# A change to a kernel

A Trainium2 kernel in raw Bass. Each change is traced through the code before it is run; then its result is given, and at the end why.

## The inputs

From the reference program:

~~~python
D_MODEL = 1024
BATCH = 1
SEQ = 256
DEPTH = 2
EPS = 1e-6
GRID_W = 64
D_MIX = D_MODEL
HEAD_DIM = 64
ATT_HEADS = (D_MIX // 2) // HEAD_DIM
ATT_KV_HEADS = 2
ATT_GROUP = ATT_HEADS // ATT_KV_HEADS
ATT_WIDTH = ATT_HEADS * HEAD_DIM
KV_WIDTH = ATT_KV_HEADS * HEAD_DIM
ATT_SCALE = HEAD_DIM ** -0.5
Q_BLOCK = 128
ROPE_THETA = 10000.0
ROPE_AXIS_DIM = HEAD_DIM // 2
HGRN_WIDTH = D_MIX // 4
HGRN_DK = 64
HGRN_DV = 64
HGRN_HEADS = HGRN_WIDTH // HGRN_DV
HGRN_CHUNK = 16
CONV_WIDTH = D_MIX - ATT_WIDTH - HGRN_WIDTH
CONV_KERNEL = 31
CONV_PAD = (CONV_KERNEL - 1) // 2
D_FF = 4 * D_MODEL
IN_COLS = ATT_WIDTH + 2 * KV_WIDTH + 5 * HGRN_WIDTH + 2 * CONV_WIDTH
N_A_LAYERS = DEPTH // 2
N_B_LAYERS = DEPTH - N_A_LAYERS
DN_ALPHA = (2.0 * DEPTH) ** 0.25
DN_BETA = (8.0 * DEPTH) ** -0.25
LN_EPS = 1e-5
HEAD_NORM_EPS = 1e-6
MIX_WIDTH = D_MODEL
MEM_LEN = 256
MEM_HEADS = 4
MEM_HEAD_DIM = D_MODEL // 16
MEM_WIDTH = MEM_HEADS * MEM_HEAD_DIM
GLA_HEADS = 4
GLA_GATE_RANK = 16
def setup_inputs(seed=0):
    out = dict(first_inputs(seed))
    for name, value in second_inputs(seed + 1).items():
        if name != "x":
            out[name + "_2"] = value
    return out
def setup_inputs(seed=0):
    import zlib
    import numpy as np
    out = dict(_drawn_inputs(seed))
    spreads = {}
    factors = {'q_norm': 5.952,
     'k_norm': 6.797,
     'conv_ln_b': 4.442,
     'a_b_gate_2': 8.0,
     'a_norm_g_2': 21.918}
    for name, (base, spread) in spreads.items():
        noise = np.random.default_rng([zlib.crc32(name.encode()), seed]).standard_normal(out[name].shape)
        drawn = base * np.exp(spread * noise) if base else spread * noise
        out[name] = jnp.asarray(drawn.astype(out[name].dtype))
    for name, factor in factors.items():
        out[name] = (out[name] * factor).astype(out[name].dtype)
    return out
~~~

## The kernel

This version passes the check below. Parts that the changes do not touch are left out, as marked.

~~~python
from contextlib import ExitStack
import numpy as np
import concourse.bass as bass
from concourse import mybir
F32 = mybir.dt.float32
BF16 = mybir.dt.bfloat16
F32R = mybir.dt.float32r
I32 = mybir.dt.int32
U32 = mybir.dt.uint32
ALU = mybir.AluOpType
ACT = mybir.ActivationFunctionType
AX = mybir.AxisListType
P = 128
LOW = 128
TOK = 256
# ... lines 16 to 18 left out
DEPTH = 2
HP = 2048
SLOTS = 4
HEAD = 64
EPS = 1e-6
LN_EPS = 1e-5
# ... lines 25 to 33 stand in the diff
MEM_H = 4
SLOT_H = 6
GROUPS = 3
DN_ALPHA = (2.0 * DEPTH) ** 0.25
# ... lines 38 to 59 left out
N_IN, N_OUT, N_UP, N_DOWN = 10, 4, 16, 16
# ... lines 61 to 64 left out
HP_FIRST = [0, N_FIRST[0]]
HP_SHARED = sum(N_FIRST) + N_SECOND[0]
HP_SECOND = [sum(N_FIRST), HP_SHARED + N_SHARED]
HP_DENSE = [HP_SECOND[l] + N_MIX2[l] + N_OUT2[l] + N_WQ for l in range(DEPTH)]
# ... lines 69 to 83 left out
N_CONST = _c
# ... lines 85 to 91 left out
class Steps:
    def __init__(self, eng, own):
        self.eng, self.own, self.count = eng, own, {}
    def mark(self, ins, s=None, n=1):
        s = self.own if s is None else s
        self.count[s.name] = self.count.get(s.name, 0) + n
        ins.then_inc(s, n)
        return self.count[s.name]
# ... lines 100 to 106 stand in the diff
        def sem(name):
            if name not in sems:
                sems[name] = ctx.enter_context(nc.semaphore(name))
            return sems[name]
        cursor = [(nc.sbuf_base + 63) // 64 * 64]
        end = nc.sbuf_usable_end // 64 * 64
        def at(name, shape, dt=F32, off=None):
            size = int(np.prod(shape[1:])) * (2 if dt == BF16 else 4)
            o = cursor[0] if off is None else off
            if off is None:
                cursor[0] += (size + 63) // 64 * 64
            assert o + size <= end, (name, o + size, end)
            return nc.alloc_sbuf_tensor_at(name, list(shape), dt, offset=o)
# ... lines 120 to 123 left out
        XH = at("xh", [P, KT, TOK], F32R)
        XL = at("xl", [P, KT, TOK], F32R)
        cursor[0] += 128
        cst0 = cursor[0]
        CST = at("cst", [P, N_CONST])
        SMALL = at("small", [P, 112])
# ... lines 130 to 142 left out
        GT = at("gt", [P, 2 * TOK])
        AC = at("ac", [P, 2 * TOK])
        EG = at("eg", [P, 2 * TOK])
        UP = at("up", [P, 2, TOK + 2 * CONV_PAD])
        W = at("w", [P, 2 * TOK])
        XX = at("xx", [P, 2, 2 * TOK])
# ... lines 149 to 154 stand in the diff
        QK = at("qk", [P, 5, TOK])
        VA = at("va", [P, TT, P])
        r1 = cursor[0]
        QK2 = at("qk2", [P, 5, TOK])
# ... lines 159 to 174 left out
        def in_line(i):
            for l in range(DEPTH):
                h0, s0, d0 = HP_FIRST[l], HP_SECOND[l], HP_DENSE[l]
# ... lines 178 to 188 left out
        def cst(name):
            a, b = CONST[name]
            return CST[:, a:b]
        def par(l, name, i=0, n=1):
            c = PAR[name][0] + i
            return PR[:, l, c:c + n]
        def flat(t):
            return t.rearrange("p a b -> p (a b)")
        def halves(t, m):
            return t.rearrange("p (b s m) -> p b s m", s=2, m=m)
        cursor[0] = mix0
# ... lines 200 to 231 left out
        cursor[0] = both
# ... lines 233 to 243 left out
        cursor[0] = topk0
# ... lines 245 to 256 left out
        cursor[0] = cd0 + 16384
# ... lines 258 to 276 left out
        cursor[0] = x0 + AHEAD * slot
# ... lines 278 to 282 left out
        cursor[0] = hot0
# ... lines 284 to 288 left out
        PS = [ctx.enter_context(nc.psum_tensor(f"lin{i}", [P, 512], F32)) for i in range(4)]
        M = [ctx.enter_context(nc.psum_tensor(f"m{i}", [P, 512], F32)) for i in range(4)]
# ... lines 291 to 304 left out
        def evicted(eng, i, it=0):
# ... lines 306 to 310 left out
        def _(sp):
            sp.dma_start(X[:], x_in.rearrange("(t p) d -> p t d", p=P)).then_inc(sem("x_loaded"), 16)
            for i in range(SLOTS):
                if i == 1:
                    sp.wait_ge(sem("x_loaded"), 16)
                sp.dma_start(RAW[:, i, :], stream[i]).then_inc(raw_loaded[i], 16)
            rounds = N_HP // SLOTS
            with sp.Fori(1, rounds) as g:
                for i in range(SLOTS):
                    sp.wait_ge(lo_ready, g * SLOTS + (i + 1 - SLOTS))
                    sp.dma_start(RAW[:, i, :], stream[g * SLOTS + i]).then_inc(raw_loaded[i], 16)
            for i in range(SLOTS * rounds, N_HP):
                sp.wait_ge(lo_ready, i + 1 - SLOTS)
                sp.dma_start(RAW[:, i % SLOTS, :], stream[i]).then_inc(raw_loaded[i % SLOTS], 16)
# ... lines 325 to 327 left out
        def eight_heads_act(act, a, l, extra, between):
            def exps(n):
                g = 8 * l + n
                c = 16 + 8 * (n % 4)
                act.wait_ge(sem("nb_ready"), g + 1)
                if n >= 3:
                    act.wait_ge(sem("pt_done"), g - 2)
                for qt in range(2):
                    ins = act.activation(PM[:, n % 3, qt, :], SB[n % 3][:, 256 * qt:256 * qt + 256], ACT.Exp, scale=HEAD ** -0.5,
                                         bias=SMALL[:, c + 2 + qt:c + 3 + qt], accum_out=SMALL[:, c + 4 + qt:c + 5 + qt])
                a.mark(ins, sem("exp_ready"))
            def out_(n):
                act.wait_ge(sem("pv_done"), 8 * l + n + 1)
                o = 64 * (n // 4)
# ... lines 342 to 347 stand in the diff
                if n >= 2:
                    act.wait_ge(sem("pv_done"), g - 1)
                a.mark(act.activation(flat(PT[:, n % 2, :, :]), TB2[n % 2][:], ACT.Copy), sem("pt_ready"))
                if n + 2 < 8:
                    exps(n + 2)
                extra(n)
                if n >= 1:
                    out_(n - 1)
                between(n)
            out_(7)
            act.wait_ge(sem("o_ready"), 8 * l + 8)
        def attention_act(act, a, g0, heads, scale, dst, part, PM=PM, PT=PT, between=lambda n: None, panel=lambda n: None):
            def tail(n):
                g = g0 + n
                act.wait_ge(sem("pt_done"), g + 1)
                a.mark(act.activation(flat(PT[:, g % 2, :, :]), M[2][:], ACT.Copy), sem("pt_ready"))
# ... lines 364 to 366 left out
                a.mark(act.activation(dst(n), M[3][o:o + 64, 0:256], ACT.Copy), sem("o_ready"))
            for n in range(heads):
# ... lines 369 to 373 left out
                for qt in range(2):
                    ins = act.activation(PM[:, g % 2, qt, :], M[g % 2][:, 256 * qt:256 * qt + 256], ACT.Exp,
                                         scale=scale, bias=SMALL[:, c + 2 + qt:c + 3 + qt], accum_out=SMALL[:, c + 4 + qt:c + 5 + qt])
# ... lines 377 to 385 left out
        def _(act):
            a = Steps(act, sem("act_step"))
            nxt = [0]
            def hi(i, it=0):
# ... lines 390 to 392 left out
                act.activation(HI[i % SLOTS][:], RAW[:, i % SLOTS, :], ACT.Copy).then_inc(hi_ready, 1)
# ... lines 394 to 406 left out
            def rstd(out_, in_, n, eps, signal=None):
                a.step(act.activation(out_, in_, ACT.Ln, scale=1.0 / n, bias=eps))
                a.step(act.activation(out_, out_, ACT.Exp, scale=-0.5), signal)
            def sigmoid(t, signal):
                a.step(act.activation(t, t, ACT.Ln, bias=1.0))
                a.mark(act.activation(t, t, ACT.Exp, scale=-1.0), signal)
            def rms_rows(junk):
                for tt in range(TT):
                    a.step(act.activation(junk[:, tt, :], X[:, tt, :], ACT.Square, accum_out=SMALL[:, tt:tt + 1]))
                rstd(SMALL[:, 2:4], SMALL[:, 0:2], D, EPS, sem("row_rstd"))
            act.dma_start(CST[:], const_in).then_inc(sem("cst_loaded"), 16)
            act.dma_start(LBS[:], lb_in).then_inc(sem("cst_loaded"), 16)
            act.dma_start(PR[:], par_in.rearrange("l p n -> p l n")).then_inc(sem("cst_loaded"), 16)
            act.preload_act_table_set("natural_log_exp_and_others")
            act.wait_ge(sem("lb_shifted"), 1)
            a.step(act.activation(LBS[:, 0:8], LBS[:, 0:8], ACT.Exp), sem("lb_exp"))
            def mem_evict(g):
                i = HP_MEM[g]
                act.wait_ge(hp_used, i + 1)
                act.activation(KVM[g][:], PS[i % 4][:], ACT.Copy).then_inc(bank_free[i % 4], 1)
# ... lines 427 to 429 left out
            for l in range(DEPTH):
                h0 = HP_FIRST[l]
# ... lines 432 to 438 left out
                else:
                    hi_to(h0 + 3)
                    act.wait_ge(hp_used, h0)
                xh_evict(2 * l, lambda k: par(l, "norm_mix", k))
                if l == 0:
# ... lines 444 to 460 stand in the diff
                    act.wait_ge(sem("qss_done"), 3 * l + j + 1)
                    rstd(flat(QK3[:])[:, 512 * j:512 * j + n], M[2][:, 0:n], HEAD, EPS, sem("qrs_ready"))
# ... lines 463 to 468 stand in the diff
                        if l > 0:
                            act.wait_ge(sem("kvm_stored"), 32)
                        act.activation(QK[:, 4, :], b[:, 0:256], ACT.Copy)
                        ins = act.activation(flat(VA[:]), b[:, 256:512], ACT.Copy)
                    elif u in (2, 3, 8):
                        ins = act.activation(EG[:] if u == 8 else E[:, u - 2, :], b[:], ACT.Exp, scale=-1.0)
                    elif u in (5, 6):
                        ins = act.activation(flat(QK[:, 2 * u - 10:2 * u - 8, :]), b[:], ACT.Copy)
                    else:
                        ins = act.activation({0: flat(VR[:]), 1: Q[:], 7: AC[:], 9: GT[:]}[u], b[:], ACT.Copy)
                    ins.then_inc(bank_free[i % 4], 1)
# ... lines 480 to 487 stand in the diff
                    if u == 8:
# ... lines 489 to 510 stand in the diff
                        rstd(XX[:, 1, 0:256], PS[1][:, 256:512], 256, EPS, sem("crs_ready"))
                    elif n == 5:
                        act.wait_ge(sem("cy_ready"), l + 1)
                        a.step(act.activation(EG[:], AC[:], ACT.Exp, scale=-1.0))
                        sigmoid(EG[:], sem("ceg_ready"))
# ... lines 516 to 522 stand in the diff
                        act.wait_ge(sem("mt_done"), kp + 1)
                        a.mark(act.activation(flat(MEMH[:, 2 * kp:2 * kp + 2, :]), M[kp][:], ACT.Copy), sem("memh_ready"))
                h1 = h0 + N_IN + N_OUT + 1
# ... lines 526 to 533 left out
                with act.Fori(0, N_UP // 4) as it:
                    for u in range(4):
# ... lines 536 to 538 left out
                        act.activation(RB[:, u % 2, :], PS[(h1 + u) % 4][:], ACT.Relu).then_inc(bank_free[(h1 + u) % 4], 1)
# ... lines 540 to 544 left out
            for l in range(DEPTH):
# ... lines 546 to 580 left out
                if l == 0:
# ... lines 582 to 595 left out
                    a.step(act.activation(BL[k96], B[k96].rearrange("p h (n c) -> p (h n) c", c=GLA_C)[:, :, GLA_C - 1], ACT.Exp, scale=1.0 / 16), sem("gexp_ready"))
                    mixing_panel(5)
                    mixing_panel(6)
                    for j in range(2):
                        act.wait_ge(sem("gmask_ready"), j + 2)
                        a.mark(act.activation(AT0[:, 2 * j:2 * j + 2, P:TOK], M[j][:].rearrange("p (h q) -> p h q", h=2)[:, :, P:TOK], ACT.Copy), sem("gcross_ready"))
                    mixing_panel(7)
                    for j, bank in enumerate((3, 0, 1, 2)):
                        tt, c = j // 2, 2 * GLA_V * (j % 2)
                        act.wait_ge(sem("gval_done"), j + 1)
                        a.mark(act.activation(GO[:, tt, c:c + 2 * GLA_V], M[bank][:, 0:2 * GLA_V], ACT.Copy), sem("go_ready"))
# ... lines 607 to 620 left out
                    def turned(n):
                        act.wait_ge(sem("pt_done"), 16 + n + 1)
                        a.mark(act.activation(flat(PT2[:, n % 2, :, :]), M[2][:], ACT.Copy), sem("pt_ready"))
                    def head_out(n):
                        act.wait_ge(sem("pv_done"), 16 + n + 1)
                        o = 64 * (n % 2)
                        a.mark(act.activation(MIX2[o:o + 64, 6 + n // 2, :], M[3][o:o + 64, 0:256], ACT.Copy), sem("o_ready"))
                    def gate(j):
                        evicted(act, s0 + 8 + j)
                        sigmoid(RG[:, :, 256 * j:256 * j + 256], sem("rsig_ready"))
# ... lines 631 to 634 left out
                    rstd(SMALL[:, 48:56], SMALL[:, 48:56], GLA_V, EPS, sem("grs_ready"))
# ... lines 636 to 801 left out
        def eight_heads_dve(dve, v, l, between):
            scale = HEAD ** -0.5
# ... lines 804 to 825 left out
        def attention_dve(dve, v, g0, heads, scale, PM=PM, between=lambda n: None):
# ... lines 827 to 847 left out
        def _(dve):
# ... lines 849 to 853 left out
            def lo_to(n):
                while nxt[0] < min(n, N_HP):
                    lo(nxt[0])
                    nxt[0] += 1
# ... lines 858 to 873 left out
            def residual(h):
                for u in range(4):
# ... lines 876 to 880 left out
                    dve.tensor_tensor(xv, xv, PS[(h + u) % 4][:], ALU.add).then_inc(bank_free[(h + u) % 4], 1)
# ... lines 882 to 898 left out
            dve.memset(UP[:], 0.0).then_inc(sem("hid_ready"), 2)
            for l in range(DEPTH):
                h0 = HP_FIRST[l]
# ... lines 902 to 920 left out
                v.mark(dve.tensor_tensor(ACC[:], KS[:, 0, :], KS[:, 1, :], ALU.add), sem("ksum_ready"))
                lo_to(h0 + 7)
                def step(st):
                    dve.wait_ge(sem("hsc_done"), 2 * (STEPS * l + st + 1))
                    if st == 1:
                        dve.wait_ge(sem("lev_loaded"), 16)
                    if st >= 2:
                        dve.wait_ge(sem("hval_done"), 2 * (STEPS * l + st - 1))
                    for j in range(2):
                        sc, ss = M[j][:], SS[:, st % 2, j, :]
                        if st == 0:
                            ins = dve.tensor_tensor(ss.rearrange("p (h i) -> p h i", i=P), sc.rearrange("p (h i) -> p h i", i=P),
                                                    cst("ident").unsqueeze(1).to_broadcast([P, 4, P]), ALU.mult)
                        elif st <= LEVELS:
                            ins = dve.tensor_tensor(ss.rearrange("p (d h i) -> p d h i", d=2, i=64), sc.rearrange("p (d h i) -> p d h i", d=2, i=64),
                                                    LEV[:, st - 1, :, :].unsqueeze(2).to_broadcast([P, 2, 4, 64]), ALU.mult)
                        else:
                            ins = dve.tensor_copy(ss, sc)
                        v.mark(ins, sem("hsm_ready"))
                    if not 1 <= st <= LEVELS:
                        return
                    n = st - 1
                    m, blocks = 1 << n, 2 * TOK >> st
                    for d in range(2):
                        tot = F[:, d, :] if n == 0 else TOT[(n - 1) % 2][:, d, 0:2 * TOK >> n]
                        tot = tot.rearrange("p (b s) -> p b s", s=2)
                        dve.wait_ge(sem("qs_ready"), 2 * ((LEVELS + 1) * l + n) + d + 1)
                        if st < LEVELS:
                            v.mark(dve.tensor_tensor(TOT[n % 2][:, d, 0:blocks], tot[:, :, 0], tot[:, :, 1], ALU.mult))
                        for t, side in ((KS, d), (QS, 1 - d)):
                            x = halves(t[:, d, :], m)[:, :, side, :]
                            ins = dve.tensor_tensor(x, x, tot[:, :, 1 - side].unsqueeze(2).to_broadcast([P, blocks, m]), ALU.mult)
                        v.mark(ins, sem("qs_ready"))
                after = {0: h0 + 8, 2: h0 + 9, 3: h0 + 10, 5: h0 + 11, 7: h0 + 12}
                for st in range(STEPS):
# ... lines 956 to 958 left out
                    if st == 4:
                        for i in (4, 5, 6):
                            evicted(dve, h0 + i)
                        v.mark(dve.tensor_tensor(flat(QK2[:]), flat(QK[:]), flat(QK[:]), ALU.mult), sem("qsq_ready"))
# ... lines 963 to 966 left out
                v.step(dve.tensor_tensor(UP[:, :, CONV_PAD:CONV_PAD + TOK], AC[:].rearrange("p (a t) -> p a t", a=2),
                                         EG[:].rearrange("p (a t) -> p a t", a=2), ALU.mult), sem("up_ready"))
                dve.wait_ge(sem("qrs_ready"), 3 * l + 3)
                v.mark(dve.scalar_tensor_tensor(out=flat(QK2[:, 0:4, :]), in0=flat(QK[:, 0:4, :]), scalar=par(l, "qg"), in1=flat(QK3[:, 0:4, :]),
# ... lines 971 to 991 stand in the diff
                        for ht in range(2):
                            c = slice(256 * ht, 256 * ht + 256)
                            v.step(dve.scalar_tensor_tensor(out=ACC[:, c], in0=ACC[:, c], scalar=par(l, "ng", ht), in1=TB[:, c],
# ... lines 995 to 1005 stand in the diff
                            c = slice(256 * ct, 256 * ct + 256)
                            v.step(dve.scalar_tensor_tensor(out=W[:, c], in0=PS[1][:, 0:256], scalar=-1.0 / 256, in1=AC[:, c], op0=ALU.mult, op1=ALU.add))
                            v.step(dve.tensor_tensor(EG[:, c], W[:, c], W[:, c], ALU.mult), sem("csq_ready"))
                    elif n == 5:
# ... lines 1010 to 1019 left out
                    elif n == 6:
                        dve.wait_ge(sem("ceg_ready"), l + 1)
# ... lines 1022 to 1028 stand in the diff
                    for kp in range(4):
                        dve.wait_ge(sem("memh_ready"), kp + 1)
                        m = slice(2 * kp, 2 * kp + 2)
# ... lines 1032 to 1084 left out
            for l in range(DEPTH):
# ... lines 1086 to 1088 left out
                if l == 0:
# ... lines 1090 to 1101 left out
                    v.step(dve.tensor_tensor(KE[k96].rearrange("p h (n c) -> p (h n) c", c=GLA_C),
                                             bc[:, :, GLA_C - 1].unsqueeze(2).to_broadcast([GLA_K, 16, GLA_C]), bc, ALU.subtract), sem("cum_ready"))
# ... lines 1104 to 1126 left out
                    def head_max(n):
# ... lines 1128 to 1130 left out
                        v.step(dve.tensor_scalar(SMALL[:, c + 2:c + 4], SMALL[:, c:c + 2], -HEAD ** -0.5, None, ALU.mult), sem("nb_ready"))
# ... lines 1132 to 1259 left out
                v.step(dve.tensor_tensor(GX[:], BS[:], BS[:, :, 0:1].to_broadcast([P, TT * PH, TOPK]), ALU.subtract), sem("gx_shifted"))
# ... lines 1261 to 1289 left out
                v.step(dve.tensor_tensor(SEL[:, 2].rearrange("p t (h k) -> p (t h) k", k=TOPK), GX[:],
                                         GSUM[:].unsqueeze(2).to_broadcast([P, TT * PH, TOPK]), ALU.mult), sem("sel_ready"))
# ... lines 1292 to 1294 left out
                def one_hots(k):
# ... lines 1296 to 1299 left out
                    dve.tensor_tensor(oa[:], cst("iota").unsqueeze(1).to_broadcast([P, UNIT, KEYS]),
                                      PB[:, 0, t:t + UNIT].unsqueeze(2).to_broadcast([P, UNIT, KEYS]), ALU.is_equal).then_inc(sem("oa_ready"), 1)
# ... lines 1302 to 1360 left out
        def _(pool):
            pool.wait_ge(sem("x_loaded"), 16)
# ... lines 1363 to 1370 stand in the diff
                    else:
                        pool.wait_ge(sem("tap_added"), n)
                        ins = pool.tensor_tensor(sums, sums, tap_product(i), ALU.add)
                    ins.then_inc(sem("tap_added"), 1)
            pool.wait_ge(sem("hval_done"), 2 * STEPS)
            pool.dma_start(MEMR[:], mem_in.rearrange("(t p) d -> p t d", p=P)).then_inc(sem("memr_loaded"), 16)
# ... lines 1377 to 1408 left out
        def _(pe):
# ... lines 1410 to 1425 left out
            def hp_wait(i, it=0, bank=True):
# ... lines 1427 to 1429 left out
            def half(i, modes, it=0, hh=XH, hl=XL, k0=0, first=True, last=True, between=lambda c: None, inst=None):
                hp_wait(i, it, first)
                def operand(start, k):
                    if inst is not None and start and k % 2 == 0:
                        pe.wait_ge(sem("xl_ready"), 4 * inst + k // 2 + 1)
                s, b = i % SLOTS, PS[i % 4]
                wh, wl = (t.rearrange("p (k n) -> p k n", k=KT) for t in (HI[s][:], low_part(i)))
                if modes == "rr":
                    for tt in range(TT):
                        if tt == 1:
                            between(0)
                        for k in range(KT):
                            operand(tt == 0, k)
                            ins = three(b[:, 256 * tt:256 * tt + 256], hh[:, k0 + k, P * tt:P * tt + P], hl[:, k0 + k, P * tt:P * tt + P],
                                        wh[:, k, :], wl[:, k, :], first and k == 0 and (last or tt == 0), last and k == KT - 1, skip_group_check=not (first and last))
                else:
                    for c, mode in enumerate(modes):
                        if c == 1:
                            between(0)
                        n = slice(P * c, P * c + P)
                        if mode == "c":
                            for k in range(KT):
                                operand(c == 0, k)
                                ins = three(b[:, 256 * c:256 * c + 256], wh[:, k, n], wl[:, k, n], hh[:, k, :], hl[:, k, :], k == 0, k == KT - 1)
                        else:
                            for tt in range(TT):
                                for k in range(KT):
                                    ins = three(b[:, 256 * c + P * tt:256 * c + P * tt + P], hh[:, k, P * tt:P * tt + P], hl[:, k, P * tt:P * tt + P],
                                                wh[:, k, n], wl[:, k, n], k == 0, k == KT - 1)
                ins.then_inc(hp_used, 1)
                between(1)
# ... lines 1461 to 1507 left out
            for l in range(DEPTH):
                h0 = HP_FIRST[l]
# ... lines 1510 to 1512 left out
                def products(st):
                    if st == 0:
                        pe.wait_ge(sem("ksum_ready"), l + 1)
                    else:
                        pe.wait_ge(sem("qs_ready"), 2 * ((LEVELS + 1) * l + st))
                        pe.wait_ge(sem("hsm_ready"), 2 * (STEPS * l + st))
                    last = [None, None]
                    for d in range(2):
                        for ht in range(2):
                            for tt in range(TT):
                                for j in range(2):
                                    o, c = slice(64 * j, 64 * j + 64), 256 * ht
                                    to = M[j][:, 256 * d + P * ht:256 * d + P * ht + P]
                                    if 1 <= st <= LEVELS:
                                        m, t = 1 << (st - 1), slice(c + P * tt, c + P * tt + P)
                                        last[j] = pe.matmul(to[:, 64 * tt:64 * tt + 64].rearrange("p (b m) -> p b m", m=m), KS[o, d, t],
                                                            halves(QS[o, d, t], m)[:, :, 1 - d, :], start=True, stop=True)
                                    elif tt == 0:
                                        key, query = c + P * d, c + P * (d if st == 0 else 1 - d)
                                        kt, qt = (ACC[o, key:key + P], Q[o, query:query + P]) if st == 0 else                                             (KS[o, d, key:key + P], QS[o, d, query:query + P])
                                        last[j] = pe.matmul(to, kt, qt, start=True, stop=True)
                    for ins in last:
                        ins.then_inc(sem("hsc_done"), 1)
                def values(st):
                    pe.wait_ge(sem("hsm_ready"), 2 * (STEPS * l + st + 1))
                    last = [None, None]
                    for d in range(2):
                        for ht in range(2):
                            for tt in range(TT):
                                for j in range(2):
                                    o, c, h = slice(64 * j, 64 * j + 64), 256 * ht, 2 * ht + j
                                    sc = SS[:, st % 2, j, 256 * d + P * ht:256 * d + P * ht + P]
                                    if 1 <= st <= LEVELS:
                                        m = 1 << (st - 1)
                                        last[j] = pe.matmul(halves(M[3][o, c + P * tt:c + P * tt + P], m)[:, :, 1 - d, :], VR[:, tt, 64 * h:64 * h + 64],
                                                            sc[:, 64 * tt:64 * tt + 64].rearrange("p (b m) -> p b m", m=m),
                                                            start=False, stop=False, skip_group_check=True)
                                    elif tt == 0:
                                        query = c + P * (d if st == 0 else 1 - d)
                                        last[j] = pe.matmul(M[3][o, query:query + P], VR[:, d, 64 * h:64 * h + 64], sc, start=(st == 0 and d == 0 and ht == 0),
# ... lines 1553 to 1561 stand in the diff
                    values(st)
                    if st + 1 < STEPS:
                        products(st + 1)
                    if 5 <= st < 8:
                        j = st - 5
                        pe.wait_ge(sem("qsq_ready"), l + 1)
                        if j > 0:
                            pe.wait_ge(sem("qrs_ready"), 3 * l + j)
                        over_heads(j, "blk", "qss_done")
# ... lines 1571 to 1579 stand in the diff
                    for ct in range(2):
                        ins = pe.matmul(PS[1][:, c0:c0 + 256], cst("ones"), src[:, 256 * ct:256 * ct + 256], start=(ct == 0), stop=(ct == 1))
                    ins.then_inc(sem(done), 1)
                for u in range(5):
                    half(h0 + u, "rr" if u == 0 else "cr" if u == 4 else "cc", inst=2 * l if u == 0 else None)
# ... lines 1585 to 1604 stand in the diff
                    if n >= 3:
                        pe.wait_ge(sem("exp_ready"), g - 2)
                    for qt in range(2):
                        ins = pe.matmul(SB[n % 3][:, 256 * qt:256 * qt + 256], QK[part, n % 4, P * qt:P * qt + P], QK[part, 4, :], start=True, stop=True)
                    ins.then_inc(sem("sc_done"), 1)
                def turn(n):
                    g = 8 * l + n
                    pe.wait_ge(sem("sm_ready"), g + 1)
                    if n >= 2:
                        pe.wait_ge(sem("pt_ready"), g - 1)
                    for kt in range(2):
# ... lines 1616 to 1641 stand in the diff
                        over_channels("csq_ready", EG, 256, "cvar_done")
                    pe.wait_ge(sem("pt_ready"), g + 1)
                    if n >= 2:
                        pe.wait_ge(sem("o_ready"), g - 1)
                    elif n == 1:
                        pe.wait_ge(sem("hrs_ready"), l + 1)
# ... lines 1648 to 1674 left out
            for l in range(DEPTH):
                s0 = HP_SECOND[l]
                transposes(4 + 2 * l, X, lambda: pe.wait_ge(sem("x_ready"), 2 * l + 1), 22 if l > 0 else 0, PS[3])
# ... lines 1678 to 1683 left out
                if l == 0:
# ... lines 1685 to 1699 left out
                    keys = slice(0, 64), slice(64, 128)
# ... lines 1701 to 1955 left out
    return np.concatenate([w.reshape(k, 4, P, 2, 512)[a].transpose(2, 1, 0, 3) for a in order], 0).reshape(2 * k, P, HP)
def _constants():
# ... lines 1958 to 1966 left out
    rot = np.zeros((P, P))
# ... lines 1968 to 1983 left out
    at = np.concatenate([[0], np.cumsum(sizes)])
# ... lines 1985 to 1993 left out
def layout_first(inp):
# ... lines 1995 to 2006 left out
    par = np.concatenate([
# ... lines 2008 to 2010 left out
        f("conv_w").reshape(DEPTH, CONV_K, 2, P).transpose(0, 3, 2, 1).reshape(DEPTH, P, 62),
        _columns(f("conv_b")), _columns(f("conv_ln_g")), _columns(f("conv_ln_b"))], axis=2)
# ... lines 2013 to 2018 stand in the diff
    qk = np.arange(GLA_H * GLA_K).reshape(GLA_H, GLA_K)
    wa = f("a_w_in_2")[0]
# ... lines 2021 to 2046 left out
    rows = np.stack([np.stack([f(f"ln_{n}_g_2")[l], f(f"ln_{n}_b_2")[l]]) for l in range(DEPTH) for n in ("mix", "ffn")])
    keys = np.ascontiguousarray(f("peer_sub_keys_2").transpose(0, 3, 1, 2))
    return parts, par2, np.ascontiguousarray(f("a_w_gate2_2")[0]), rows, keys
def _level_masks():
    j, c = np.arange(P)[:, None], np.arange(64)[None, :]
    m = [[(j // (2 << n) == c >> n) & ((j >> n) % 2 == d) for d in range(2)] for n in range(LEVELS)]
    return np.ascontiguousarray(np.array(m, np.float32).transpose(2, 0, 1, 3).reshape(P, LEVELS * 128))
def _dilated_mask():
    i, j = np.arange(TOK)[:, None], np.arange(TOK)[None, :]
    groups = [(i >= j) & (i - j <= w) & ((i - j) % d == 0) for w, d in ((128, 1), (512, 4), (2048, 16))]
    m = np.where(np.stack(groups, 1), 0.0, NEG).astype(np.float32)
    return np.ascontiguousarray(m.reshape(TT, P, GROUPS * TOK).transpose(1, 0, 2))
def kernel(**inputs):
    import concourse.bacc as _bacc
    from concourse.bass_utils import run_bass_kernel_spmd
    parts, par, lb = layout_first(inputs)
    more, par2, wg2, rows, keys = layout_second(inputs)
# ... lines 2064 to 2074 stand in the diff
~~~

## The check

Each version is built for the chip and then run in the instruction-level simulator with its race detector on. The run must end, and the outputs must be finite and agree with the reference within bounds. A version can fail by a data race, a semaphore race, a deadlock, NaN or inf, wrong values, a read of memory that it has not written, or a refusal by the build. The simulator fills memory that was never written with NaN and refuses most reads of bytes that still belong to an earlier tile.

## Change 1, to the kernel above

~~~diff
--- before.py
+++ after.py
@@ -25,9 +25,12 @@
 HEADS = 4
 LEVELS = 7
 STEPS = LEVELS + 2
-DIAGS = 12
-TAPS_AT = [4, 4, 5, 4, 4, 4, 3, 3]
 CONV_K = 31
+DIAGS = 18
+DIAGS_LATER = 22
+PE_TAPS = DIAGS + DIAGS_LATER
+POOL_TAPS = 2 * CONV_K - PE_TAPS
+TAPS_AT = [6, 7, 7, 7, 7, 6]
 CONV_PAD = 15
 D_FF = 4096
 GLA_H, GLA_K, GLA_V, GLA_C = 4, 96, 192, 64
@@ -100,7 +103,7 @@
     def step(self, ins, s=None):
         s = self.own if s is None else s
         self.eng.wait_ge(s, self.mark(ins, s))
-def build(nc, stream, x_in, mem_in, const_in, par_in, lb_in, par2_in, wg2_in, mask_in, lev_in, rows_in, sk_in, out):
+def build(nc, stream, x_in, mem_in, const_in, par_in, lb_in, par2_in, wg2_in, mask_in, lev_in, rows_in, sk_in, diag_in, out):
     ctx = ExitStack()
     with ctx:
         sems = {}
@@ -149,6 +152,7 @@
         TB = at("tb", [P, 2 * TOK])
         ACC = at("acc", [P, 2 * TOK])
         SCN = at("scn", [P, 2 * TOK])
+        DG2 = at("dg2", [P, DIAGS_LATER, P], off=cursor[0])
         TOT = [at("tot0", [P, 2, TOK]), at("tot1", [P, 2, TOK // 2])]
         SS = at("ss", [P, 2, 2, 512])
         DG = at("dg", [P, DIAGS, P])
@@ -342,6 +346,7 @@
                 a.mark(act.activation(MIXF[o:o + 64, n % 4, :], OB2[n % 2][o:o + 64, 0:256], ACT.Copy), sem("o_ready"))
             exps(0)
             exps(1)
+            extra(-1)
             for n in range(8):
                 g = 8 * l + n
                 act.wait_ge(sem("pt_done"), g + 1)
@@ -444,17 +449,11 @@
                     hi_to(h0 + 3)
                 else:
                     mem_evict(1)
-                def diags(n0, n1):
-                    for n in range(n0, n1):
-                        m = CONV_K * l + n
-                        if n >= DIAGS:
-                            act.wait_ge(sem("diag_used"), m - DIAGS + 1)
-                        a.mark(act.activation(DG[:, n % DIAGS, :], cst("ident"), ACT.Copy, scale=par(l, "cw", n)), sem("diag_ready"))
                 def products(n0, n1):
                     act.wait_ge(sem("up_ready"), l + 1)
                     for i in range(n0, n1):
                         if i >= 4:
-                            act.wait_ge(sem("tap_added"), CONV_K * l + i - 3)
+                            act.wait_ge(sem("tap_added"), POOL_TAPS * l + i - 3)
                         a.mark(act.activation(tap_product(i), UP[:, 1, i:i + TOK], ACT.Copy, scale=par(l, "cw", CONV_K + i)), sem("tap_made"))
                 def qk_rstd(j):
                     n = 512 if j < 2 else 256
@@ -463,6 +462,12 @@
                 for u in range(N_IN):
                     hi_to(h0 + u + 4)
                     i = h0 + u
+                    if u == 1:
+                        act.dma_start(flat(DG[:]), diag_in[l][:, 0:P * DIAGS]).then_inc(sem("diag_loaded"), 16)
+                    if u == 9:
+                        products(0, 4)
+                        act.wait_ge(sem("hval_done"), 2 * STEPS * (l + 1))
+                        act.dma_start(flat(DG2[:]), diag_in[l][:, P * DIAGS:P * PE_TAPS]).then_inc(sem("diag_loaded"), 16)
                     act.wait_ge(hp_used, i + 1)
                     b = PS[i % 4]
                     if u == 4:
@@ -480,8 +485,6 @@
                     if u in (2, 3, 8):
                         evicted(act, i)
                         sigmoid(EG[:] if u == 8 else E[:, u - 2, :], sem("gates_ready"))
-                    if u == 5:
-                        diags(0, DIAGS)
                     if u == 7:
                         qk_rstd(0)
                         qk_rstd(1)
@@ -489,22 +492,15 @@
                         qk_rstd(2)
                 evicted(act, h0 + 9)
                 hi_to(h0 + N_IN + N_OUT)
-                taps = [sum(TAPS_AT[:k]) for k in range(len(TAPS_AT) + 1)]
-                products(0, 4)
-                diags(DIAGS, taps[4])
-                products(4, 8)
-                a.step(act.activation(SCN[:], GT[:], ACT.Exp, scale=-1.0))
-                sigmoid(SCN[:], sem("scn_ready"))
-                products(8, 12)
-                act.wait_ge(sem("hss_done"), l + 1)
-                rstd(TB[:], M[3][:], HEAD, EPS, sem("hrs_ready"))
-                def more_diags(n):
-                    if n < 2:
-                        for i in range(taps[4 + 2 * n], taps[6 + 2 * n]):
-                            diags(i, i + 1)
-                            p = 12 + 8 * n + i - taps[4 + 2 * n]
-                            products(p, p + 1)
-                        products(p + 1, 20 if n == 0 else CONV_K)
+                products(4, 6)
+                def more_products(n):
+                    if n < 0:
+                        a.step(act.activation(SCN[:], GT[:], ACT.Exp, scale=-1.0))
+                        sigmoid(SCN[:], sem("scn_ready"))
+                        act.wait_ge(sem("hss_done"), l + 1)
+                        rstd(TB[:], M[3][:], HEAD, EPS, sem("hrs_ready"))
+                    elif n < 2:
+                        products(6 + 8 * n, 14 + 8 * n)
                 def conv_silu(n):
                     if n == 4:
                         act.wait_ge(sem("cvar_done"), l + 1)
@@ -516,7 +512,7 @@
                     elif n == 6:
                         act.wait_ge(sem("mix_ready"), l + 1)
                         a.mark(act.activation(flat(XH[:, 4:8, :]), flat(MIXF[:, 4:8, :]), ACT.Copy), sem("mixh_ready"))
-                eight_heads_act(act, a, l, more_diags, conv_silu)
+                eight_heads_act(act, a, l, more_products, conv_silu)
                 a.step(act.activation(flat(XH[:, 0:4, :]), flat(MIXF[:, 0:4, :]), ACT.Copy), sem("mixh_ready"))
                 if l == 0:
                     for kp in range(4):
@@ -971,21 +967,23 @@
                                                 op0=ALU.mult, op1=ALU.mult))
                 v.step(dve.scalar_tensor_tensor(out=QK2[:, 4, :], in0=QK[:, 4, :], scalar=par(l, "kg"), in1=QK3[:, 4, :],
                                                 op0=ALU.mult, op1=ALU.mult), sem("qn_ready"))
-                dve.wait_ge(sem("hval_done"), 2 * STEPS * (l + 1))
-                v.step(dve.tensor_copy(ACC[:], M[3][:]))
-                v.mark(dve.tensor_tensor(XX[:, 0, :], ACC[:], ACC[:], ALU.mult), sem("hsq_ready"))
                 v.mark(dve.tensor_tensor(QK3[:], QK2[:], cst("cos").unsqueeze(1).to_broadcast([P, 5, TOK]), ALU.mult))
                 for j in range(3):
                     n = 2 if j < 2 else 1
                     dve.wait_ge(sem("rot_done"), 3 * l + j + 1)
-                    v.step(dve.tensor_tensor(QK[:, 2 * j:2 * j + n, :], M[2][:, 0:256 * n].rearrange("p (a t) -> p a t", t=TOK),
-                                             cst("sin").unsqueeze(1).to_broadcast([P, n, TOK]), ALU.mult), sem("rot_read"))
+                    v.mark(dve.tensor_tensor(QK[:, 2 * j:2 * j + n, :], M[j][:, 0:256 * n].rearrange("p (a t) -> p a t", t=TOK),
+                                             cst("sin").unsqueeze(1).to_broadcast([P, n, TOK]), ALU.mult))
                 dve.wait_ge(sem("dve_step"), v.count["dve_step"])
                 v.step(dve.tensor_tensor(flat(QK[:]), flat(QK[:]), flat(QK3[:]), ALU.add), sem("qk_ready"))
+                dve.wait_ge(sem("hval_done"), 2 * STEPS * (l + 1))
+                v.step(dve.tensor_copy(ACC[:], M[3][:]))
+                v.mark(dve.tensor_tensor(XX[:, 0, :], ACC[:], ACC[:], ALU.mult), sem("hsq_ready"))
                 def mix_low(a, b, n):
                     dve.wait_ge(sem("mixh_ready"), n)
                     v.step(dve.tensor_tensor(flat(XL[:, a:b, :]), flat(MIXF[:, a:b, :]), flat(XH[:, a:b, :].bitcast(F32)), ALU.subtract), sem("mixl_ready"))
                 def other_outputs(n):
+                    if n in (0, 4):
+                        lo_to(h0 + N_IN + N_OUT - (n == 0))
                     if n == 1:
                         dve.wait_ge(sem("hrs_ready"), l + 1)
                         v.step(dve.tensor_tensor(SCN[:], SCN[:], GT[:], ALU.mult))
@@ -995,11 +993,11 @@
                                                             op0=ALU.mult, op1=ALU.mult))
                         v.step(dve.tensor_tensor(flat(MIXF[:, 4:6, :]), ACC[:], SCN[:], ALU.mult))
                     elif n == 2:
-                        dve.wait_ge(sem("diag_used"), CONV_K * (l + 1))
-                        dve.wait_ge(sem("tap_added"), CONV_K * (l + 1))
-                        for ct, sums in enumerate((PS[1][:, 0:256], W[:, 256:512])):
-                            c = slice(256 * ct, 256 * ct + 256)
-                            v.step(dve.tensor_scalar(AC[:, c], sums, par(l, "cb", ct), None, ALU.add), sem("cy0_ready"))
+                        dve.wait_ge(sem("taps_done"), l + 1)
+                        dve.wait_ge(sem("tap_added"), POOL_TAPS * (l + 1))
+                        v.step(dve.tensor_scalar(AC[:, 0:256], PS[1][:, 0:256], par(l, "cb", 0), None, ALU.add), sem("cy0_ready"))
+                        v.step(dve.scalar_tensor_tensor(out=AC[:, 256:512], in0=PS[1][:, 256:512], scalar=par(l, "cb", 1), in1=W[:, 256:512],
+                                                        op0=ALU.add, op1=ALU.add), sem("cy0_ready"))
                     elif n == 3:
                         dve.wait_ge(sem("csum_done"), l + 1)
                         for ct in range(2):
@@ -1022,7 +1020,7 @@
                         v.step(dve.tensor_tensor(flat(MIXF[:, 6:8, :]), AC[:], EG[:], ALU.mult), sem("mix_ready"))
                     elif n == 7:
                         mix_low(4, 8, 2 * l + 1)
-                lo_to(h0 + N_IN + N_OUT)
+                lo_to(h0 + N_IN + N_OUT - 2)
                 eight_heads_dve(dve, v, l, other_outputs)
                 mix_low(0, 4, 2 * l + 2)
                 if l == 0:
@@ -1363,8 +1361,8 @@
             pool.dma_start(LEV[:], lev_in).then_inc(sem("lev_loaded"), 16)
             def add_products(l):
                 sums = W[:, 256:512]
-                for i in range(CONV_K):
-                    n = CONV_K * l + i
+                for i in range(POOL_TAPS):
+                    n = POOL_TAPS * l + i
                     pool.wait_ge(sem("tap_made"), n + 1)
                     if i == 0:
                         ins = pool.tensor_copy(sums, tap_product(i))
@@ -1553,9 +1551,9 @@
                                                             stop=(st > LEVELS), skip_group_check=True)
                     for ins in last:
                         ins.then_inc(sem("hval_done"), 1)
-                def over_heads(j, lhs, done):
+                def over_heads(j, lhs, done, bank=M[2]):
                     n = 512 if j < 2 else 256
-                    pe.matmul(M[2][:, 0:n], cst(lhs), flat(QK2[:])[:, 512 * j:512 * j + n], start=True, stop=True).then_inc(sem(done), 1)
+                    pe.matmul(bank[:, 0:n], cst(lhs), flat(QK2[:])[:, 512 * j:512 * j + n], start=True, stop=True).then_inc(sem(done), 1)
                 def recurrence(st):
                     if st >= STEPS:
                         return
@@ -1571,9 +1569,13 @@
                 done = [0]
                 def taps(k):
                     for n in range(done[0], done[0] + TAPS_AT[k]):
-                        pe.wait_ge(sem("diag_ready"), CONV_K * l + n + 1)
-                        pe.matmul(PS[1][:, 0:256], DG[:, n % DIAGS, :], UP[:, 0, n:n + TOK], start=(n == 0), stop=(n == CONV_K - 1))\
-                          .then_inc(sem("diag_used"), 1)
+                        if n in (0, DIAGS):
+                            pe.wait_ge(sem("diag_loaded"), 16 * (2 * l + 1 + (n > 0)))
+                        ct, i = (0, n) if n < CONV_K else (1, n - CONV_K + POOL_TAPS)
+                        ins = pe.matmul(PS[1][:, 256 * ct:256 * ct + 256], DG[:, n, :] if n < DIAGS else DG2[:, n - DIAGS, :], UP[:, ct, i:i + TOK],
+                                        start=(n == 0), stop=(i == CONV_K - 1), skip_group_check=True)
+                    if n == PE_TAPS - 1:
+                        ins.then_inc(sem("taps_done"), 1)
                     done[0] += TAPS_AT[k]
                 def over_channels(ready, src, c0, done):
                     pe.wait_ge(sem(ready), 2 * (l + 1))
@@ -1585,20 +1587,19 @@
                 evicted(pe, h0)
                 evicted(pe, h0 + 1)
                 products(0)
+                def turned_pairs():
+                    pe.wait_ge(sem("qn_ready"), l + 1)
+                    for j in range(3):
+                        over_heads(j, "rot", "rot_done", M[j])
+                def within(u, c):
+                    recurrence(2 * (u - 5) + c)
+                    if 2 * (u - 5) + c == STEPS - 1:
+                        turned_pairs()
                 for u in range(5, N_IN):
-                    half(h0 + u, "cc", between=lambda c: recurrence(2 * (u - 5) + c))
+                    half(h0 + u, "cc", between=lambda c: within(u, c))
                 for u in range(N_IN - 4, N_IN):
                     evicted(pe, h0 + u)
                 pe.wait_ge(sem("up_ready"), l + 1)
-                pe.wait_ge(sem("qn_ready"), l + 1)
-                for j in range(3):
-                    if j > 0:
-                        pe.wait_ge(sem("rot_read"), 3 * l + j)
-                    over_heads(j, "rot", "rot_done")
-                    taps(j)
-                    if j == 0:
-                        pe.wait_ge(sem("hsq_ready"), l + 1)
-                        pe.matmul(M[3][:], cst("blk"), XX[:, 0, :], start=True, stop=True).then_inc(sem("hss_done"), 1)
                 pe.wait_ge(sem("qk_ready"), l + 1)
                 def scores(n):
                     part, g = slice(64 * (n // 4), 64 * (n // 4) + 64), 8 * l + n
@@ -1616,26 +1617,22 @@
                         for qt in range(2):
                             ins = pe.transpose(TB2[n % 2][:, 256 * kt + P * qt:256 * kt + P * qt + P], PM[:, n % 3, qt, P * kt:P * kt + P], cst("ident"))
                     ins.then_inc(sem("pt_done"), 1)
-                def keep_warm(n):
-                    for _ in range(n):
-                        pe.matmul(PS[1][:, 256:512], cst("ident"), CST[:, 0:256], start=False, stop=False, skip_group_check=True)
                 for n in range(3):
                     scores(n)
-                taps(3)
-                keep_warm(8)
+                pe.wait_ge(sem("hsq_ready"), l + 1)
+                pe.matmul(M[3][:], cst("blk"), XX[:, 0, :], start=True, stop=True).then_inc(sem("hss_done"), 1)
+                taps(0)
                 turn(0)
                 for n in range(8):
                     g, o = 8 * l + n, 64 * (n // 4)
-                    if n == 1:
-                        keep_warm(6)
                     if n + 1 < 8:
                         turn(n + 1)
-                    if n < 2:
-                        taps(4 + 2 * n)
+                    if n < 3:
+                        taps(1 + 2 * n)
                     if n + 3 < 8:
                         scores(n + 3)
                     if n < 2:
-                        taps(5 + 2 * n)
+                        taps(2 + 2 * n)
                     elif n == 2:
                         over_channels("cy0_ready", AC, 0, "csum_done")
                     elif n == 3:
@@ -2013,6 +2010,13 @@
     lb = np.stack([f("hgrn_lb_fwd"), f("hgrn_lb_bwd")], 1).reshape(DEPTH, 2, 2, P).transpose(3, 0, 1, 2).reshape(P, 8)
     lb = np.concatenate([lb, np.zeros((P, 8), np.float32)], 1)
     return parts, par, lb
+def _tap_matrices(w):
+    d = np.zeros((DEPTH, P, PE_TAPS, P), np.float32)
+    p = np.arange(P)
+    for n in range(PE_TAPS):
+        ct, i = (0, n) if n < CONV_K else (1, n - CONV_K + POOL_TAPS)
+        d[:, p, n, p] = w[:, i, P * ct:P * ct + P]
+    return d.reshape(DEPTH, P, PE_TAPS * P)
 def layout_second(inp):
     f = lambda n: np.asarray(inp[n])
     parts = []
@@ -2064,11 +2068,11 @@
     f = lambda n: np.asarray(inputs[n])
     arrays = {"stream": np.concatenate(parts + more, 0), "x": f("x")[0], "mem": f("mem_2")[0], "consts": _constants(),
               "par": np.ascontiguousarray(par), "lb": np.ascontiguousarray(lb), "par2": par2, "wg2": wg2,
-              "mask": _dilated_mask(), "lev": _level_masks(), "rows": rows, "keys": keys}
+              "mask": _dilated_mask(), "lev": _level_masks(), "rows": rows, "keys": keys, "taps": _tap_matrices(f("conv_w"))}
     nc = _bacc.Bacc("TRN2", target_bir_lowering=False, num_devices=1)
     aps = {k: nc.dram_tensor(k, v.shape, F32, kind="ExternalInput").ap() for k, v in arrays.items()}
     out = nc.dram_tensor("out", (TOK, D), F32, kind="ExternalOutput").ap()
     build(nc, aps["stream"], aps["x"], aps["mem"], aps["consts"], aps["par"], aps["lb"], aps["par2"], aps["wg2"], aps["mask"],
-          aps["lev"], aps["rows"], aps["keys"], out)
+          aps["lev"], aps["rows"], aps["keys"], aps["taps"], out)
     r = run_bass_kernel_spmd(nc, [arrays], core_ids=[0])
     return np.asarray(r.results[0]["out"]).reshape(1, TOK, D)
~~~

### Trace

1. Hunks in order.
 - Constants: DIAGS 12→18, DIAGS_LATER 22, PE_TAPS 40, POOL_TAPS 22, six-entry TAPS_AT.
 - `build` gains `diag_in`.
 - `DG2` is laid at `off=cursor[0]`, over TOT and SS. DG grows.
 - `eight_heads_act`: adds `extra(-1)`.
 - Activation queue: `diags` is gone. Two DMAs fill DG (u=1) and DG2 (u=9) and signal `diag_loaded`; `products(0, 4)` moves to u=9, the rest into `more_products`.
 - Vector: rotations read `M[j]`, ACC/`hsq_ready` comes after `qk_ready`, `taps_done` replaces `diag_used`, and AC's second half adds PSUM and W. `lo_to` is split.
 - Pool: 22 taps.
 - Tensor: `over_heads` takes a bank, `taps` reads DG/DG2, `turned_pairs` runs in the last recurrence step, `keep_warm` is gone.
 - Host: `_tap_matrices`, and a "taps" input.

2. Tap counts. 6+7+7+7+7+6 = 40 = PE_TAPS. n=0 gives (ct 0, i 0), n=30 gives (0, 30), n=31 gives (1, 22), n=39 gives (1, 30). Pool covers ct 1, i 0..21, so all 62 taps appear once. Act makes 0–3, 4–5, 6–13 and 14–21: 22. The host uses the same map, and `d[:, p, n, p]` has shape (2, 128), matching `w[:, i, P*ct:P*ct+P]`. These agree.

3. Accumulation in PS[1]. Only n=0 has `start=True`, which clears the written bits of the whole bank. Tap n=31 has `start=False` into columns 256:512, whose bits are clear, so it overwrites and the rest add; the PSUM page of the Trainium skill states this. The earlier owner of the bank is evicted by `for u in range(N_IN - 4, N_IN): evicted(pe, h0 + u)`. The later `start=True` of `over_channels` waits for both `cy0_ready` marks, which follow Vector's reads. Closed. The new `scalar_tensor_tensor` has one PSUM input and one SBUF input, which is legal.

4. DG2's bytes. TOT is 2048 + 1024, SS is 8192: 11264. DG2 is 22·512 = 11264, so it ends exactly where DG begins. Is SS still being read when the DMA lands? `act.wait_ge(sem("hval_done"), 2 * STEPS * (l + 1))` follows the last SS read by the tensor queue, and that read follows Vector's last TOT work through `qs_ready` and `hsm_ready`. In layer 1 Vector rewrites TOT after it has passed `taps_done`, l+1. MEMR's placement is left out; it also loads after `hval_done`, so an overlap with SS cannot be judged. Nor can the buffer of `tap_product`, whose definition is not printed. DG's extra 3072 bytes cannot be summed either.

5. Can u=9 deadlock? Act needs `up_ready` first: Vector needs step 8, whose scores are issued in recurrence(7), after half 8, and the u=8 gates, which Act has already made. Then `hval_done` 18(l+1) comes from recurrence(8), in half 9 at `between(0)`, before `turned_pairs` waits. `qn_ready` needs `qrs_ready` 3l+3, made by `qk_rstd(2)` before u=9. Its `qss_done` comes from recurrence(7). Half 9 then finishes and Act evicts it. No cycle is printed here.

6. Banks of `turned_pairs`. M[0] and M[1] held the step-8 scores; `values(8)` waits for `hsm_ready` of both, so Vector has copied them. M[2] was read by Act before `qrs_ready`, hence before `qn_ready`. Vector's three rotation reads precede `qk_ready`, and scores wait for `qk_ready`. M[3] is copied to ACC before `hsq_ready`, and the block sum waits for that. Dropping `rot_read` is therefore covered.

7. Moved waits around the heads. Vector's order is now `qk_ready`, then ACC and `hsq_ready`, then `lo_to(h0 + 12)`, then heads. The tensor queue issues three scores, waits for `hsq_ready`, issues the sum, then taps(0). Act does exps(0), exps(1), then `extra(-1)` waiting for `hss_done`. Nothing among these points backward. taps(5) is issued at n=2, so `taps_done` arrives with its 40th matmul; `csum` then waits for `cy0_ready`, so Vector and the tensor queue alternate without a knot in the printed lines.

8. `diag_loaded`, by value. Layer 0: the DMA at u=1 adds 16, the DMA at u=9 adds 16. The reader does `if n in (0, DIAGS): pe.wait_ge(sem("diag_loaded"), 16 * (2 * l + 1 + (n > 0)))`: 16 at n=0, 32 at n=18. Layer 1: 48 and 64. DIAGS=18 falls inside taps(2) (13..19), so that wait is met before DG2 is read. The totals agree.

9. Can the wait for 16 be met by something other than DG's DMA? Between the two `act.dma_start` lines Act executes `hp_used`, `qss_done`, `up_ready` and `hval_done` waits, among others. None of the printed ones depends on DG's arrival: the only waiter on `diag_loaded` is the tensor queue at taps(0), after scores(2), and no printed Act wait before the second DMA follows it. So DG's DMA may still be in flight when DG2's is issued, and both add to one semaphore before the wait for 16 is reached.

10. Does the shared Activation queue order them? The DMA page of the Trainium skill says completion is not first-in-first-out per issuing engine, and warns that two DMAs in flight on one semaphore can pass a wait for the first with some parts contributed by the second; it asks for one semaphore per in-flight slot. Thus 16 can be made of part of DG and part of DG2, or wholly of DG2's 16. The matmul of n=0 would then read DG unlanded. Layer 1 repeats it: base 32, both transfers able to supply the 16 to reach 48. The wait for 32 (or 64) is sound, since it needs both.

11. Would the long time between u=1 and u=9 excuse it? That is timing, not an order; eight panels of work make the bad value unlikely, but a race detector judges order. The other printed multi-DMA code does not lean on partial sums: RAW has `raw_loaded[i]` per slot, and `kvm_stored` waits for 32.

12. Reuse of DG in layer 1: Act's u=1 DMA follows its h0 waits on `hp_used`, which come from tensor work after layer 0's taps; matmuls complete in order. Safe.

13. Weighing. Arithmetic, accumulation and banks hold in what is printed. The fault found is the wait at n=0, which increments of either DMA can meet, on every schedule as an unordered pair. The possible MEMR or `tap_product` overlap rests on unseen lines. The forecast is a semaphore race on `diag_loaded`; values in a quiet run would probably be right.

Verdict before the run: it fails with a semaphore race (chance of passing: 24 in 100).

### Result

The version failed with a semaphore race.

~~~text
SemaphoreRace: PE (I-9083) waits for semaphore $121 diag_loaded >= 16, which can be met by Activation (I-287) (incremented it to 16) and also by Activation (I-362) (incremented it to 32): on hardware the wait may pass after either.
~~~

## Trying a fix

Steps 9 and 10 found this: `diag_loaded >= 16` at tap 0 can be met by I-287, DG's transfer, or I-362, DG2's. Here each transfer gets its own count. Separate semaphores supply that without delaying the Activation queue, and cover layer 1's wait for 48 too.

~~~diff
--- before.py
+++ after.py
@@ -468,5 +468,5 @@
                         products(0, 4)
                         act.wait_ge(sem("hval_done"), 2 * STEPS * (l + 1))
-                        act.dma_start(flat(DG2[:]), diag_in[l][:, P * DIAGS:P * PE_TAPS]).then_inc(sem("diag_loaded"), 16)
+                        act.dma_start(flat(DG2[:]), diag_in[l][:, P * DIAGS:P * PE_TAPS]).then_inc(sem("diag2_loaded"), 16)
                     act.wait_ge(hp_used, i + 1)
                     b = PS[i % 4]
@@ -1571,5 +1571,5 @@
                     for n in range(done[0], done[0] + TAPS_AT[k]):
                         if n in (0, DIAGS):
-                            pe.wait_ge(sem("diag_loaded"), 16 * (2 * l + 1 + (n > 0)))
+                            pe.wait_ge(sem("diag2_loaded" if n > 0 else "diag_loaded"), 16 * (l + 1))
                         ct, i = (0, n) if n < CONV_K else (1, n - CONV_K + POOL_TAPS)
                         ins = pe.matmul(PS[1][:, 256 * ct:256 * ct + 256], DG[:, n, :] if n < DIAGS else DG2[:, n - DIAGS, :], UP[:, ct, i:i + TOK],
~~~

Each semaphore now gets 16 per layer, and taps 0 and 18 wait for 16, then 32. Layer 1's transfers are issued behind tensor work that follows layer 0's waits, so they cannot fill them. One semaphore is added, while the change dropped three. The remaining risk is a hidden overlap of DG2 with MEMR or the tap buffer, whose placement is left out. A pass is more likely than not. Chance of passing: 77 in 100.

The patched version passed the check.

The run confirms that the race on `diag_loaded` is gone, and no second fault showed; the patched version was not run on a chip. The patch cures the fault with no added order and gives up neither the overlap of the two transfers nor any part of the change. Its worry over MEMR and the tap buffer rested on left-out lines.

## Why change 1 failed

A wait for at least a count proves one DMA's arrival when any increment that it does not count is ordered after the wait, or after the increments that it counts. The DMA page of the Trainium skill gives the reason: completion is not first-in-first-out per issuing engine. Before the change the diagonals were made by `act.activation`, each with its own `diag_ready` mark from one engine in order, so no DMA count was involved.

A chip could be harmed, since the first taps could read DG before it has landed; the long gap makes that improbable, not excluded.

The trace in hindsight. The forecast was right. Steps 9 and 10 decided it, and step 8's totals hold as totals.

Step 1 says that the rest of the products go into `more_products`, but `products(4, 6)` stands before it, right after `hi_to(h0 + N_IN + N_OUT)`. Step 9's "only waiter" leaves out the wait at n = 18 in taps(2), which is later still and changes nothing.

Step 4's doubts over MEMR and `tap_product` rested on left-out lines; the patched version keeps DG2's place, and the check raised nothing there. Steps 5 and 7 argued freedom from deadlock partly across left-out lines; the patched version's run bears them out in the simulator.

To carry over. When two DMAs increment one semaphore and a wait counts only the first, check that the second's increments are ordered after that wait or after the first's increments. Being issued later, even on the same queue, is no such order. Where neither order holds, give each DMA its own semaphore, add one of these orders, or wait for the total of both.
